# A change to a kernel

A Trainium2 kernel in Tile. Each change is traced through the code before it is run; then its result is given, and at the end why.

## The inputs

From the reference program:

~~~python
D_MODEL = 1024
BATCH = 1
SEQ = 512
DEPTH = 2
DEC_BATCH = 8
DEC_SEQ = 8
PAST_LEN = 2048
PAGE_SIZE = 128
N_META = 16
D_FF = 2816
SSD_HEADS = 8
SSD_HEAD_DIM = 64
SSD_INNER = SSD_HEADS * SSD_HEAD_DIM
SSD_GROUPS = 2
SSD_STATE = 64
SSD_CONV = 4
SSD_CONV_DIM = SSD_INNER + 2 * SSD_GROUPS * SSD_STATE
CHUNK = 128
SB_HEADS = 8
SB_HEAD_DIM = 64
SB_WIDTH = SB_HEADS * SB_HEAD_DIM
BLOCK_Q = 128
D_MIX = SSD_INNER + SB_WIDTH
IN_COLS = SSD_INNER + SSD_CONV_DIM + SSD_HEADS + 3 * SB_WIDTH
EPS = 1e-6
kernel_name = 'hymba_ssd_stickbreaking_macaron_step'
~~~

The reference program's inputs, by name, type and shape:

~~~text
x_prompt: float32 [1, 512, 1024]
x_sample: float32 [8, 8, 1024]
cache_k: float32 [2, 160, 128, 8, 64]
cache_v: float32 [2, 160, 128, 8, 64]
state_ssm: float32 [2, 8, 8, 64, 64]
state_conv: float32 [2, 8, 3, 768]
page_table: int32 [8, 16]
meta_tokens: float32 [16, 1024]
norm_ffn1: float32 [2, 1024]
ffn1_w_gu: float32 [2, 1024, 5632]
ffn1_w_down: float32 [2, 2816, 1024]
norm_mix: float32 [2, 1024]
w_in: float32 [2, 1024, 2824]
conv_w: float32 [2, 4, 768]
conv_b: float32 [2, 768]
dt_bias: float32 [2, 8]
A_log: float32 [2, 8]
D_skip: float32 [2, 8]
ssd_norm: float32 [2, 512]
q_norm: float32 [2, 64]
k_norm: float32 [2, 64]
sb_bias: float32 [2, 8]
sb_out_norm: float32 [2, 512]
w_out: float32 [2, 1024, 1024]
norm_ffn2: float32 [2, 1024]
ffn2_w_gu: float32 [2, 1024, 5632]
ffn2_w_down: float32 [2, 2816, 1024]
~~~

## The kernel

This version passes the check below. Parts that the changes do not touch are left out, as marked.

~~~python
from contextlib import ExitStack, contextmanager, nullcontext
import numpy as np
import concourse.bass as bass
import concourse.tile as tile
from concourse import mybir
F32 = mybir.dt.float32
F32R = mybir.dt.float32r
BF16 = mybir.dt.bfloat16
I32 = mybir.dt.int32
AF = mybir.ActivationFunctionType
ALU = mybir.AluOpType
PSUM = bass.MemoryType.PSUM
DRAM = bass.MemoryType.DRAM
D = 1024
KD = 8
DFF = 2816
NTOK = 592
NPHYS = 160
BIG = -30000.0
FAR = -1e20
CHUNKS = [(0, 16), (16, 128), (144, 128), (272, 128), (400, 128), (528, 64)]
def const_arrays():
# ... lines 23 to 31 left out
    same = q64[:, None] // 8 == q64[None, :] // 8
# ... lines 33 to 38 left out
    sm = np.zeros((128, 8))
# ... lines 40 to 53 left out
    same = q64[:, None] // 8 == q64[None, :] // 8
# ... lines 55 to 72 left out
def pack(d):
    off, o = {}, 0
    for k, v in d.items():
        off[k] = (o, v.shape[1])
        o += v.shape[1]
    return off, np.ascontiguousarray(np.concatenate(list(d.values()), 1))
ORDER = "dts conv k z scan kfin vout P0-8 P8-10 P10-12 mix newk tail kout xload".split()
PRI = {"gemm": 508, "scan": 0, "kfin": 1140, "newk": 2458, "dts": 0, "gemm:k": 0, "gemm:conv": 199, "gemm:wo": 693, "tail": 799, "gemm:z": 1391}
UNIT = {
# ... lines 82 to 88 left out
class Kern:
    def __init__(self, tc, ctx, I, O, CA, CM):
        self.tc, self.nc, self.I, self.O = tc, tc.nc, I, O
        self.CA, self.CM = CA, CM
        pool = lambda name, bufs, **kw: ctx.enter_context(tc.tile_pool(name=name, bufs=bufs, **kw))
        self.cp = pool("cp", 1)
        self.ap = pool("ap", 14)
        self.xp = pool("xp", 1)
        self.hp_ = pool("xh", 16)
        self.wp = pool("wp", 3)
        self.tp = pool("tp", 6)
        self.kv = pool("kv", 2)
        self.sm = pool("sm", 2)
# ... lines 102 to 107 left out
    def cst(self, shape, name, dt=F32):
        return self.cp.tile(shape, dt, name=name)
    def act(self, name, shape=None, dt=F32):
        return self.ap.tile(shape or [128, NTOK], dt, name=name, tag="a")
    def tmp(self, name, shape=None, dt=F32):
        return self.tp.tile(shape or [128, 620], dt, name=name, tag="t")
    XTAGS = ["dec", "dec", "hx", "hx", "e2", "xd", "xe", "yt"]
    def hidden(self, name):
        self.nh = (getattr(self, "nh", 0) + 1) % 16
        if self.nh < 2:
            return self.kv.tile([128, NTOK], F32R, name=name, tag="kn", bufs=6)
        return self.ap.tile([128, NTOK], F32R, name=name, tag="a")
    def ssd(self, name, shape, tag=None):
        tag = tag or name
        return self.xp.tile(shape, F32, name=name, tag=tag, bufs=self.XTAGS.count(tag))
    def xtiles(self):
        self.X = [self.xp.tile([128, NTOK], F32, name=f"x{k}", tag=t, bufs=self.XTAGS.count(t))
                  for k, t in enumerate(self.XTAGS)]
    def half(self, name, dt=F32R, shape=None):
        return self.hp_.tile(shape or [128, NTOK], dt, name=name, tag="xh")
    def small(self, name, shape, dt=F32, bufs=None):
        return self.sm.tile(shape, dt, name=name, tag=name, bufs=bufs)
    WIDE, NARROW, PAST = ("g", "pm", "g", "pm", "g", "sc"), ("g",), ("sc", "pw", "po")
    def bank(self, name, shape=None, cycle=None):
        cycle = cycle or self.cycle
        self.turn += 1
        tag = cycle[self.turn % len(cycle)]
        pool = {"g": self.pg, "pm": self.pm}.get(tag, self.pq)
        return pool.tile(shape or [128, 512], F32, name=name, tag=tag)
    def pair(self, name, cycle=None):
        return [self.bank(f"{name}{h}", None, cycle) for h in range(2)]
    def own(self, tag, shape):
        return self.pq.tile(shape, F32, name=tag, tag=tag)
    def mis(self, shape, name="mis"):
        return self.pm.tile(shape, F32, name=name, tag="pm")
    @contextmanager
    def together(self, after=()):
        self.grp, self.after = [], list(after)
        yield
        g, self.grp = self.grp, None
        sync, order = (mybir.DependencyInfo(c, mybir.DependencyReason.DATA)
# ... lines 149 to 151 left out
        for i in made[self.seen:]:
            for o in i.outs:
                ap = getattr(o, "bass_ap", None)
                if ap is not None and i.name not in names:
                    self.writers.setdefault(ap.tensor.name, []).append(i.name)
        self.seen = len(made)
        first = g[0]
        of = lambda i: [a.bass_ap.tensor.name for a in i.ins if getattr(a, "bass_ap", None) is not None]
        own = set(of(first))
        need = [w for t in dict.fromkeys(t for i in g[1:] for t in of(i)) if t not in own for w in self.writers.get(t, [])[-8:]]
        for w in dict.fromkeys(need):
            self.tc.add_manual_dep(first, w, sync, reason="together")
        for i in self.after:
            self.tc.add_manual_dep(first, i.name, order, reason="together")
        for x, y in zip(g, g[1:]):
            self.tc.add_manual_dep(y, x.name, order, reason="together")
    def mm(self, *a, **k):
        if not self.grp:
            i = self.nc.tensor.matmul(*a, **k).ins
        else:
            with self.tc.high_priority(100000):
                i = self.nc.tensor.matmul(*a, **k).ins
        if self.grp is not None:
            self.grp.append(i)
        return i
    def cols(self, c0, n):
        self.c0, self.n = c0, n
        self.c1 = c0 + 2 * n
    def hv(self, t):
        return t[:, self.c0:self.c1].rearrange("p (a n) -> p a n", a=2)
    def each(self, ps, t):
        tv = self.hv(t)
        return [(ps[h][:, 0:self.n], tv[:, h, :]) for h in range(2)]
    def times_r(self, ps, t, P=128):
        tv, rv = self.hv(t), self.hv(self.R)
        for h in range(2):
            self.nc.vector.tensor_tensor(tv[0:P, h, :], ps[h][0:P, 0:self.n], rv[0:P, h, :], ALU.mult)
    def setup(self):
        nc, I = self.nc, self.I
# ... lines 191 to 210 left out
        nc, I = self.nc, self.I
# ... lines 212 to 228 left out
    def setup_rest(self):
        nc, I = self.nc, self.I
# ... lines 231 to 248 left out
        nc.vector.tensor_copy(d2[0:8, 0:128].rearrange("p (h d) -> p h d", h=2),
                              dk[0:8, 0:2].unsqueeze(2).to_broadcast([8, 2, 64]))
        dpt = self.mis([128, 8], "dpt")
        nc.tensor.transpose(dpt, d2[0:8, 0:128], self.ident[0:8, 0:8])
        self.dcol = self.cst([128, 8], "dcol")
        nc.vector.tensor_copy(self.dcol, dpt)
        self.hp = self.cst([128, 48], "hp")
        for i, nm in enumerate(("dt_bias", "A_log", "sb_bias")):
            nc.sync.dma_start(self.hp[:, i * 16:(i + 1) * 16],
                              I[nm].rearrange("l h -> (l h)").partition_broadcast(128))
# ... lines 259 to 287 left out
        nc.vector.tensor_copy(vf, ptv)
        nc.vector.tensor_scalar(kf, kf, 128.0, self.c_koff, ALU.mult, ALU.add)
        nc.vector.tensor_scalar(vf, vf, 128.0, self.c_voff, ALU.mult, ALU.add)
        nc.vector.tensor_scalar(kf, kf, 0.5, None, ALU.mult)
        nc.vector.tensor_scalar(vf, vf, 0.5, None, ALU.mult)
        self.kidx, self.vidx = [], []
        for l in range(2):
            ki = self.cst([128, 8, 8], f"ki{l}", I32)
            nc.vector.scalar_tensor_tensor(ki, kf.unsqueeze(2).to_broadcast([128, 8, 8]), float(l * NPHYS * 64),
                                           self.c_kt16[:, 0:8].unsqueeze(1).to_broadcast([128, 8, 8]),
                                           ALU.add, ALU.add)
            vi = self.cst([128, 32, 2], f"vi{l}", I32)
            nc.vector.scalar_tensor_tensor(vi, vf.unsqueeze(2).to_broadcast([128, 32, 2]), float(l * NPHYS * 64),
                                           self.c_kt16[:, 0:2].unsqueeze(1).to_broadcast([128, 32, 2]),
                                           ALU.add, ALU.add)
            self.kidx.append(ki)
            self.vidx.append(vi)
# ... lines 305 to 321 left out
    def pcl(self, nm, l, k):
        c, per = self.pcol[nm]
        c += l * per + k
        return self.par[:, c:c + 1]
    def load_x(self):
        nc, I = self.nc, self.I
        self.xtiles()
        src = [(I["meta_tokens"], 16, 0)]
        xp = I["x_prompt"][0]
# ... lines 331 to 333 left out
        toks = [(self.kv.tile([128, 1024], F32, name="xt", tag="kn", bufs=6), n, c) for _, n, c in src]
# ... lines 335 to 339 left out
        for k in range(KD):
            ps = self.pair("xps")
            for t, n, c in toks:
                o = ps[0][:, c:c + n] if c < 400 else ps[1][:, c - 400:c - 400 + n]
                nc.tensor.transpose(o, t[0:n, k * 128:k * 128 + 128], self.ident[0:n, 0:n])
            nc.vector.tensor_copy(self.X[k][:, 0:400], ps[0][:, 0:400])
            nc.scalar.activation(self.X[k][:, 400:592], ps[1][:, 0:192], AF.Copy)
            if k == 0:
                self.split0 = self.split(self.raw0, 4, 0)
            self.norm_tile(k, "norm_ffn1", 0, nc.gpsimd if k in (1, 3, 5) else nc.vector,
                           None if k % 2 else nc.gpsimd)
    def store_y(self, h):
        nc = self.nc
        for b in range(5):
            n = 128 if b < 4 else 64
            c = 16 + 128 * b
            ps = self.bank("yps", None, self.PAST)
            for k in range(4):
                nc.tensor.transpose(ps[0:n, k * 128:k * 128 + 128], self.X[4 * h + k][:, c:c + n], self.ident)
            dst = self.O["y_prompt"][0, b * 128:(b + 1) * 128, :] if b < 4 else \
                self.O["y_sample"].rearrange("b t d -> (b t) d")
            y = self.tmp("y", [128, 512])
            if b % 2:
                nc.scalar.activation(y[0:n, :], ps[0:n, :], AF.Copy)
            else:
                nc.vector.tensor_copy(y[0:n, :], ps[0:n, :])
            nc.sync.dma_start(dst[:, h * 512:(h + 1) * 512], y[0:n, :])
    def split_f(self, src, k):
        nc = self.nc
        a, b = self.c0, self.c1
        self.XH[k], self.XL[k] = self.half("mh"), self.half("ml")
        nc.scalar.activation(self.XH[k][:, a:b], src[:, a:b], AF.Copy)
        nc.vector.tensor_tensor(self.XL[k][:, a:b], src[:, a:b], self.XH[k][:, a:b].bitcast(F32), ALU.subtract)
    def norm_tile(self, k, nm, l, eng=None, sqeng=None):
        nc = self.nc
        a, b = self.c0, self.c1
        x = self.X[k]
        gain = self.pcl(nm, l, k)
        self.XH[k], self.XL[k] = self.half("xh"), self.half("xl")
        nc.scalar.activation(self.XH[k][:, a:b], x[:, a:b], AF.Copy, scale=gain)
        nc.vector.scalar_tensor_tensor(self.XL[k][:, a:b], x[:, a:b], gain, self.XH[k][:, a:b].bitcast(F32),
                                       ALU.mult, ALU.subtract)
        sq = self.tmp("sq")
        if sqeng:
            sqeng.tensor_tensor(sq[:, a:b], x[:, a:b], x[:, a:b], ALU.mult)
        else:
            nc.scalar.activation(sq[:, a:b], x[:, a:b], AF.Square)
        if k == 0:
            self.acc = sq
        elif k == KD - 1:
            self.sq = sq
        else:
            (eng or nc.vector).tensor_tensor(self.acc[:, a:b], self.acc[:, a:b], sq[:, a:b], ALU.add)
    def groups(self):
        return [self.c0 + 128 * i for i in range(4)] + [self.c1 - 128]
    def sums(self, A, B, x, w, t, sel):
        n = self.c1 - self.c0 - 512
        for p, c, m in ((A, self.c0, 512), (B, self.c0 + 512, n)):
            self.nc.tensor.matmul(p[w * x:w * x + w, 0:m], sel, t[:, c:c + m], start=True, stop=True)
            yield
    def by_token(self, A, B, wait):
        nc = self.nc
        n = self.c1 - self.c0
        s = self.tmp("sums")
        nc.scalar.activation(s[:, 0:512], A, AF.Copy)
        nc.scalar.activation(s[:, 512:n], B[:, 0:n - 512], AF.Copy)
        for _ in range(wait):
            yield
        for i in range(4):
            nc.tensor.transpose(A[:, 128 * i:128 * i + 128], s[:, 128 * i:128 * i + 128], self.ident)
            yield
        nc.tensor.transpose(B, s[:, n - 128:n], self.ident)
        yield
    def tok(self, nm, dt=F32, n=8, bufs=1):
        return self.small(nm, [128, 5, 8], dt, bufs)[:, :, 0:n]
    def gather_sums(self, A, B, n, w):
        nc = self.nc
        v = self.tok("rv", n=n)
        pA, pB = A.rearrange("p (g c) -> p g c", c=128), B.unsqueeze(1)
        for p, o in ((pA, v[:, 0:4]), (pB, v[:, 4:5])):
            if w:
                u = p[:, :, ::w]
                k = 128 // w
                s = self.tok("rs", n=4)[:, 0:p.shape[1]]
                nc.vector.tensor_copy(s[:, :, 0:k], u)
                while k > n:
                    k //= 2
                    d = o if k == n else s[:, :, 0:k]
                    nc.vector.tensor_tensor(d, s[:, :, 0:2 * k:2], s[:, :, 1:2 * k:2], ALU.add)
            else:
                nc.vector.tensor_copy(o.rearrange("p g (m u) -> p g m u", u=2),
                                      p.rearrange("p g (m c) -> p g m c", c=32)[:, :, :, 0:2])
        return v
    def rsqrt(self, v, n, inv):
        nc = self.nc
        y, w, hi, lo = self.tok("ry", n=n), self.tok("rw", n=n), self.tok("rhi", F32R, n), self.tok("rlo", F32R, n)
        nc.vector.tensor_scalar(v, v, inv, 1e-6, ALU.mult, ALU.add)
        nc.vector.tensor_scalar(y.bitcast(I32), v.bitcast(I32), -0.5, float(0x5f3759df), ALU.mult, ALU.add)
        for _ in range(3):
            nc.vector.tensor_tensor(w, y, y, ALU.mult)
            nc.vector.scalar_tensor_tensor(w, w, -0.5, v, ALU.mult, ALU.mult)
            nc.vector.scalar_tensor_tensor(y, w, 1.5, y, ALU.add, ALU.mult)
        nc.vector.tensor_copy(hi, y)
        nc.vector.tensor_tensor(lo, y, hi.bitcast(F32), ALU.subtract)
        return y, (hi, lo, y)
    def spread(self, out, r, i, j, w):
        n = 128 // w
        parts, one = (r[0:2], self.identr) if w == 1 else (r[2:3], self.ident)
        for x, part in enumerate(parts):
            for u in range(w):
                self.mm(out[n * u:n * u + n], part[:, i, j + u:j + u + 1].to_broadcast([128, n]), one,
                        start=(x == 0), stop=(x == len(parts) - 1), skip_group_check=True)
            yield
    def spread_all(self, r, j, w, A, B):
        for i in range(4):
            yield from self.spread(A[:, 128 * i:128 * i + 128], r, i, j, w)
        yield from self.spread(B, r, 4, j, w)
    def both(self, A, B, t):
        a, b = self.c0, self.c1
        return [(A, t[:, a:a + 512]), (B[:, 128 - (b - a - 512):128], t[:, a + 512:b])]
    def factor(self, squares, inv, wait):
        nc = self.nc
        R = self.R = self.cp.tile([128, NTOK], F32, name="R", tag="R")
        rt = self.rt = self.small("rt", [128, 5, 1], bufs=1)
        def flow():
            for _ in range(wait[0]):
                yield
            A, B = self.own("po", [128, 512]), self.own("pw", [128, 128])
            w = 128 // len(squares)
            for x, s in enumerate(squares):
                yield from self.sums(A, B, x, w, s, self.c_ones.to_broadcast([128, w]))
            yield from self.by_token(A, B, wait[1])
            y, r = self.rsqrt(self.gather_sums(A, B, 1, w), 1, inv)
            nc.vector.tensor_copy(rt, y)
            for _ in range(wait[2]):
                yield
            yield from self.spread_all(r, 0, 1, A, B)
            for p, o in self.both(A, B, R):
                nc.scalar.activation(o, p, AF.Copy)
            self.hold = False
        self.hold = True
        self.flows.append(flow())
    def norm_end(self):
        self.factor([self.acc, self.sq], 1.0 / D, (8, 0, 20))
        self.acc = self.sq = None
    def raw(self, src, r0, nk, c0, ncol):
        t = self.wp.tile([128, 4, 256], F32, name="raw", tag="raw", bufs=3)
        self.nc.sync.dma_start(t[:, 0:nk, 0:ncol],
                               src[r0:r0 + nk * 128, c0:c0 + ncol].rearrange("(k p) c -> p k c", p=128))
        return t
    def split(self, t, nk, j):
        nc = self.nc
        hi = self.wp.tile([128, 4, 128], F32R, name="whi", tag="whi", bufs=3)
        lo = self.wp.tile([128, 4, 128], F32R, name="wlo", tag="wlo", bufs=3)
        s = t[:, 0:nk, j * 128:(j + 1) * 128]
        nc.scalar.activation(hi[:, 0:nk], s, AF.Copy)
        nc.vector.tensor_tensor(lo[:, 0:nk], s, hi[:, 0:nk].bitcast(F32), ALU.subtract)
        return hi, lo
    def mm3(self, ps, hi, lo, nk, XH, XL, first, last):
        nc = self.nc
        for h in range(2):
            for k in range(nk):
                for i, (w, x) in enumerate(((hi, XH[k]), (hi, XL[k]), (lo, XH[k]))):
                    nc.tensor.matmul(ps[h][:, 0:self.n], w[:, k, :], self.hv(x)[:, h, :],
                                     start=(first and k == 0 and i == 0),
                                     stop=(last and k == nk - 1 and i == 2))
                    self.step()
    def step(self):
        for f in list(self.flows):
            if next(f, self) is self:
                self.flows.remove(f)
    def drain(self):
        while self.flows:
            self.step()
    def ahead(self, what=None, unit=None):
        if not self.p0:
            return nullcontext()
        now = self.tc.cur_priority - self.p0
        u = UNIT.get(f"{what or self.gn}{unit}") if unit is not None else None
        if u is not None:
            return self.tc.high_priority(now - u)
        if what and unit is not None:
            return nullcontext()
        d = PRI.get(what) if what else PRI.get("gemm:" + self.gn, PRI["gemm"])
        return nullcontext() if d is None else self.tc.high_priority(max(0, now - d))
    def gemm(self, src, r0, nk, c0, XH, XL, done, wide=2):
        kcs = []
        k = 0
        while k < nk:
            n = min(4, nk - k)
            kcs.append((k, n))
            k += n
        raws = {}
# ... lines 533 to 536 left out
        def part(k, n, m, ps):
            if k not in raws:
                raws[k] = self.raw0 or self.raw(src, r0 + k * 128, n, c0, wide * 128)
                self.raw0 = None
            with self.ahead(None, base + m):
                hi, lo = self.split0 or self.split(raws[k], n, m)
                self.split0 = None
            self.mm3(ps, hi, lo, n, XH[k:], XL[k:], k == 0, k + n == nk)
        wait = self.wait_done
        for m in range(wide):
            ps = self.pair("g")
            for k, n in kcs:
                part(k, n, m, ps)
            wait.append((done, m, ps))
            if not self.hold:
                with self.ahead(None, base + m):
                    for f, i, p in wait:
                        f(i, p)
                wait.clear()
    def ffn(self, wgu, wdn, after, between=None):
        nc = self.nc
        a, b = self.c0, self.c1
        R = self.R
        XH, XL = list(self.XH), list(self.XL)
        for j0, nj in ((0, 8), (8, 8), (16, 6)):
            HH, HL, gs = [], [], []
            def gate(m, ps):
                g = self.tmp("gs")
                self.times_r(ps, g)
                nc.scalar.activation(g[:, a:b], g[:, a:b], AF.Silu)
                gs.append(g)
            def up(m, ps):
                u = self.tmp("us")
                self.times_r(ps, u)
                nc.vector.tensor_tensor(u[:, a:b], u[:, a:b], gs.pop(0)[:, a:b], ALU.mult)
                hh, hl = self.hidden("hh"), self.hidden("hl")
                nc.scalar.activation(hh[:, a:b], u[:, a:b], AF.Copy)
                nc.vector.tensor_tensor(hl[:, a:b], u[:, a:b], hh[:, a:b].bitcast(F32), ALU.subtract)
                HH.append(hh)
                HL.append(hl)
# ... lines 577 to 580 left out
            for mp in range(4):
                def down(mi, ps):
                    x = self.X[2 * mp + mi]
                    for p, v in self.each(ps, x):
                        nc.vector.scalar_tensor_tensor(v, p, 0.5, v, ALU.mult, ALU.add)
                    if j0 == 16:
                        after(2 * mp + mi)
# ... lines 588 to 590 left out
    def mixer(self, l):
        nc, I, O = self.nc, self.I, self.O
        win = I["w_in"][l]
        R = self.R
        XH, XL = list(self.XH), list(self.XL)
        spill = self.dr.tile([KD, 128, NTOK], F32, name=f"spill{l}")
# ... lines 597 to 599 left out
        S = {}
# ... lines 601 to 607 left out
        OT = q
        c0 = self.c0, self.n
        c1 = (16, 288) if l == 1 else c0
        def heads_k():
            S["k"] = self.heads(win, 1800, "k")
        def gate():
            self.cols(*c1)
            self.gate_in(win)
            self.cols(*c0)
        def mix():
            self.cols(*c1)
            self.gates()
            self.mix_ssd()
            self.cols(*c0)
        def xload():
            self.xtiles()
            for k in range(KD):
                nc.sync.dma_start(self.X[k], spill[k])
        steps = {"dts": lambda: self.dts(win), "conv": lambda: self.conv(win), "scan": self.scan,
                 "k": heads_k, "z": gate,
                 "kfin": lambda: self.head_norm(S["k"], "k_norm", ("g",)), "vout": self.v_out,
                 "mix": mix, "kout": lambda: self.k_out(S["k"]), "xload": xload,
                 "tail": lambda: self.prompt_tail(q, S["k"]), "newk": lambda: self.new_keys(q, S["k"])}
        for st in ORDER:
            self.gn = st
            with self.ahead(st if st[0] != "P" else "prompt"):
                if st[0] == "P":
                    self.prompt_attn(q, S["k"], OT, *[int(x) for x in st[1:].split("-")])
                else:
                    steps[st]()
        self.gn = "wo"
        self.cols(*c1)
        wo = I["w_out"][l]
        def odone(m, ps):
            x = self.X[m]
            for p, v in self.each(ps, x):
                nc.vector.tensor_tensor(v, p, v, ALU.add)
        MH, ML = list(self.XH), list(self.XL)
        for mp in range(4):
            self.gemm(wo, 0, 4, mp * 256, MH, ML, lambda m, ps: odone(2 * mp + m, ps))
        nc.vector.tensor_tensor(self.oP, self.oP, self.tn, ALU.mult)
        nc.vector.tensor_tensor(self.oP, self.oP, self.on, ALU.add)
        for m in range(4):
            nc.vector.tensor_copy(OT[m][:, 512:528], self.tail[:, m, :])
            nc.vector.tensor_copy(OT[m][:, 528:592], self.oP[:, m, :])
        self.p0 = None
        self.cycle = self.WIDE
        self.mix_sb(OT)
        MH, ML = list(self.XH), list(self.XL)
        def last(m, ps):
            t = self.tmp("ot")
            self.times_r(ps, t)
            x = self.X[m]
            a, b = self.c0, self.c1
            nc.vector.tensor_tensor(x[:, a:b], x[:, a:b], t[:, a:b], ALU.add)
            self.norm_tile(m, "norm_ffn2", l, nc.gpsimd)
        for mp in range(4):
            self.gemm(wo, 512, 4, mp * 256, MH[4:], ML[4:], lambda m, ps, mp=mp: last(2 * mp + m, ps))
        self.norm_end()
    def queries(self, win):
        nc, l = self.nc, self.l
        q = []
        g = self.pcl("q_norm", l, 0)
        A, B = self.own("sc", [128, 512]), self.own("pw", [128, 512])
        wait = (0, 16, 20)
        def flow(m, s):
            for _ in range(wait[0]):
                yield
            yield from self.sums(A, B, m, 32, s, self.c_half)
            if m < 3:
                return
            yield from self.by_token(A, B[:, 0:128], wait[1])
            v = self.gather_sums(A, B[:, 0:128], 8, 0)
            rt2 = self.tok("rt2", n=1)
            nc.vector.tensor_tensor(rt2, self.rt, self.rt, ALU.mult)
            nc.vector.tensor_tensor(v, v, rt2.to_broadcast([128, 5, 8]), ALU.mult)
            y, r = self.rsqrt(v, 8, 1.0 / 64)
            self.r8, self.nr8 = (self.small(n, [128, 5, 8], bufs=1) for n in ("r8", "nr8"))
            for _ in range(wait[2]):
                yield
            hb = B.rearrange("p (m t) -> p m t", m=4)
            for i in range(4):
                yield from self.spread(hb[:, i], r, 4, 2 * i, 2)
            nc.vector.tensor_scalar(self.r8, y, 0.125, None, ALU.mult)
            nc.vector.tensor_scalar(self.nr8, y, -0.125, None, ALU.mult)
            self.qs, self.qt = self.small("qs", [128, 4, 64], bufs=1), self.small("qt", [128, 4, 32], bufs=1)
            for i in range(4):
                nc.vector.tensor_tensor(self.qs[:, i], q[i][:, 528:592], hb[:, i, 64:128], ALU.mult)
            qd = self.dr.tile([128, 256], F32, name=f"qd{l}")
            nc.sync.dma_start(qd, self.qs.rearrange("p m t -> p (m t)"))
            self.rep = self.cp.tile([128, 4, 4, 64], F32, name="rep", tag="rep")
            for a in range(4):
                nc.sync.dma_start(self.rep[32 * a:32 * a + 32].rearrange("p b m t -> p b (m t)"),
                                  qd.rearrange("(b p) x -> p b x", p=32))
            for i in range(4):
                nc.vector.tensor_tensor(self.qt[:, i], q[i][:, 496:528], hb[:, i, 32:64], ALU.mult)
        def done(m, ps):
            t, s = self.act("q"), self.tmp("hsq")
            for (p, v), (_, w), h in zip(self.each(ps, t), self.each(ps, s), range(2)):
                nc.scalar.activation(w, p, AF.Square)
                nc.vector.scalar_tensor_tensor(v, p, g, self.hv(self.R)[:, h, :], ALU.mult, ALU.mult)
            q.append(t)
            self.flows.append(flow(len(q) - 1, s))
        for p in range(2):
            self.gemm(win, 0, 8, 1288 + p * 256, self.XH, self.XL, done)
        return q
    def heads(self, win, c0, nm):
        T = []
        def done(m, ps):
            t = self.act(nm)
            self.times_r(ps, t)
            T.append(t)
        for p in range(2):
            self.gemm(win, 0, 8, c0 + p * 256, self.XH, self.XL, done)
        return T
    def head_norm(self, T, gain, cycle):
        nc = self.nc
        A, B = self.bank("ss", None, cycle), self.bank("ss", None, cycle)
        a, b = self.c0, self.c1
        run = lambda g: [None for _ in g]
        for m, t in enumerate(T):
            s = self.tmp("hsq")
            nc.scalar.activation(s[:, a:b], t[:, a:b], AF.Square)
            run(self.sums(A, B, m, 32, s, self.c_half))
        run(self.by_token(A, B[:, 0:128], 0))
        _, r = self.rsqrt(self.gather_sums(A, B[:, 0:128], 8, 0), 8, 1.0 / 64)
        g = self.pcl(gain, self.l, 0)
        B = self.bank("hb", [128, 4, 128], cycle)
        for m in range(4):
            A = self.bank("hb", None, cycle)
            with self.together():
                run(self.spread_all(r, 2 * m, 2, A, B[:, m]))
            for p, v in self.both(A, B[:, m], T[m]):
                nc.vector.scalar_tensor_tensor(v, v, g, p, ALU.mult, ALU.mult)
    def tok_major(self, tiles, c, n, out):
        nc = self.nc
        ps = self.bank("tm")
        for m in range(4):
            nc.tensor.transpose(ps[0:n, m * 128:(m + 1) * 128], tiles[m][:, c:c + n], self.ident)
        nc.scalar.activation(out[0:n, :], ps[0:n, :], AF.Copy)
    def kv_dst(self, nm, b):
        if b < 5:
            n = 128 if b < 4 else 16
            return self.O[nm + "_prompt"][self.l, 0, b * 128:b * 128 + n].rearrange("t h d -> t (h d)"), b * 128, n
        return self.O[nm + "_sample"][self.l].rearrange("b t h d -> (b t) (h d)"), 528, 64
    def k_out(self, k):
        for b in range(6):
            dst, c, n = self.kv_dst("k", b)
            t = self.tmp("ko", [128, 512])
            self.tok_major(k, c, n, t)
            self.nc.sync.dma_start(dst, t[0:n, :])
    def values(self, win):
        nc, l = self.nc, self.l
        ps = [self.bank("v") for _ in range(5)]
        for kp in range(4):
            t = self.wp.tile([128, 4, 256], F32, name="raw", tag="raw", bufs=3)
            tv = t.rearrange("p a b -> p (a b)").rearrange("p (k c) -> p k c", k=2)
            nc.sync.dma_start(tv, win[kp * 256:kp * 256 + 256, 2312:2824].rearrange("(k p) c -> p k c", p=128))
            for u in range(2):
                k = 2 * kp + u
                hi, lo = self.split(t[:, 2 * u:2 * u + 2].rearrange("p a b -> p (a b)").rearrange("p (x c) -> p x c", c=128), 4, 0)
                for i, (w, x) in enumerate(((hi, self.XH[k]), (hi, self.XL[k]), (lo, self.XH[k]))):
                    for c, t0 in enumerate(self.groups()):
                        nc.tensor.matmul(ps[c], x[:, t0:t0 + 128], w.rearrange("p x c -> p (x c)"), start=(k == 0 and i == 0),
                                         stop=(k == 7 and i == 2))
                        self.step()
        self.vd = self.dr.tile([NTOK, 512], F32, name=f"vd{l}")
        for c in range(5):
# ... lines 776 to 781 left out
            for b in (c,) if c < 4 else (4, 5):
                dst, t0, n = self.kv_dst("v", b)
                r = t0 - self.groups()[c]
                nc.sync.dma_start(dst, v[r:r + n])
    def v_out(self):
        self.V = []
        for b in range(6):
            _, t0, n = self.kv_dst("v", b)
            t = self.half("vk", F32, [128, 512])
            self.nc.sync.dma_start(t[0:n, :], self.vd[t0:t0 + n])
            self.V.append(t)
    def conv(self, win):
        nc, R, l, I, O = self.nc, self.R, self.l, self.I, self.O
# ... lines 795 to 805 left out
        def done(m, ps):
            j = len(self.XC)
            u = self.tmp("u")
            nc.vector.memset(u[:, 0:3], 0.0)
# ... lines 810 to 820 left out
            for t in range(1, 4):
                nc.vector.scalar_tensor_tensor(acc[:, 0:616], u[:, t:t + 616], w[t], acc[:, 0:616],
                                               ALU.mult, ALU.add)
            nc.scalar.activation(u[:, 0:616], acc[:, 0:616], AF.Sigmoid)
            xc = self.act("xc")
# ... lines 826 to 840 left out
    def dts(self, win):
# ... lines 842 to 852 left out
        for k in range(KD):
            for i, x in enumerate((self.XH[k], self.XL[k])):
                for h in range(2):
                    nc.tensor.matmul(ps[h][0:40, 0:self.n], wt[k // 4][:, k % 4, :], self.hv(x)[:, h, :],
# ... lines 857 to 860 left out
        nc.vector.memset(pt, 0.0)
        for c, (t0, L) in enumerate(CHUNKS):
            nc.tensor.matmul(pt[0:L, c, :], df[0:40, t0:t0 + L], self.c_dsel[0:40, :], start=True, stop=True)
        sm = lambda n: self.small(n, [128, 6, 8], bufs=1)
        x, e, t, t2, p, self.dt, self.dA = (sm(n) for n in ("dx", "de", "dtn", "dt2", "dp", "dtv", "dA"))
        bc = lambda a: a.unsqueeze(1).to_broadcast([128, 6, 8])
        nc.vector.tensor_tensor(x, pt, bc(self.hp[:, l * 8:l * 8 + 8]), ALU.add)
        nc.vector.scalar_tensor_tensor(e, x, -1.0, x, ALU.mult, ALU.max)
        nc.scalar.activation(e, e, AF.Exp, scale=-1.0)
        nc.vector.tensor_scalar(t, e, 2.0, None, ALU.add)
        nc.vector.reciprocal(t, t)
        nc.vector.tensor_tensor(t, t, e, ALU.mult)
        nc.vector.tensor_tensor(t2, t, t, ALU.mult)
        nc.vector.tensor_scalar(p, t2, 1.0 / 15, None, ALU.mult)
        for c in (13, 11, 9, 7, 5, 3):
            nc.vector.scalar_tensor_tensor(p, p, 1.0 / c, t2, ALU.add, ALU.mult)
        nc.vector.scalar_tensor_tensor(p, p, 1.0, t, ALU.add, ALU.mult)
        nc.vector.tensor_scalar(x, x, 0.0, None, ALU.max)
        nc.vector.scalar_tensor_tensor(self.dt, p, 2.0, x, ALU.mult, ALU.add)
        nc.vector.tensor_tensor(self.dA, self.dt, bc(self.nA[:, l * 8:l * 8 + 8]), ALU.mult)
        self.dAr = [self.small(n, [128, 6, 8], F32R, bufs=1) for n in ("dAh", "dAl")]
        nc.vector.tensor_copy(self.dAr[0], self.dA)
        nc.vector.tensor_tensor(self.dAr[1], self.dA, self.dAr[0].bitcast(F32), ALU.subtract)
    def scan(self):
        nc, l, I, O = self.nc, self.l, self.I, self.O
        hT = self.small("hT", [128, 256], bufs=1)
        for c, (t0, L) in enumerate(CHUNKS):
            with self.ahead("scan", c):
                self.chunk(c, t0, L, hT)
            if c == 4:
                ps = self.mis([128, 2, 128], "hps")
# ... lines 892 to 899 left out
    def chunk(self, c, t0, L, hT):
        nc, l, I, O = self.nc, self.l, self.I, self.O
        XC = self.XC
# ... lines 903 to 913 left out
        else:
            nc.tensor.matmul(pc[:, 8:16], self.c_ones[0:L].to_broadcast([L, 128]), dA, start=True, stop=True)
        csn = self.small("csn", [128, 8])
        te = self.small("te", [128, 8])
        nc.vector.tensor_scalar(csn[0:L], pc[0:L, 0:8], -1.0, None, ALU.mult)
        nc.vector.tensor_tensor(te[0:L], pc[0:L, 8:16], csn[0:L], ALU.add)
        nc.scalar.activation(te[0:L], te[0:L], AF.Exp)
        if not smp:
# ... lines 922 to 924 left out
        if c > 0:
            pe = self.mis([128, 4, 128], "pe")
            with self.together():
                for j in range(4):
                    for u in range(2):
                        self.mm(pe[64 * u:64 * u + 64, j, 0:L], self.dA[0:L, c, 2 * j + u:2 * j + u + 1].to_broadcast([L, 64]),
                                tri, start=True, stop=True, skip_group_check=True)
            nc.scalar.activation(E2[:, :, 0:L], pe[:, :, 0:L], AF.Exp)
        dec = []
        for g in range(2):
            pd = self.mis([128, 4, L], "pd")
            nc.tensor.matmul(pd[0:L], self.m_id[0:L, 0:L], msk.unsqueeze(1).to_broadcast([L, 4, L]), start=True, stop=False)
            for h in range(4):
                for x, d in enumerate(self.dAr):
                    nc.tensor.matmul(pd[0:L, h, :], d[0:L, c, 4 * g + h:4 * g + h + 1].to_broadcast([L, L]), trir,
                                     start=False, stop=(h == 3 and x == 1))
            d = self.ssd("dec", [128, 4, L])
# ... lines 942 to 945 left out
        for g in range(2):
            nc.scalar.copy(cb[64 * g:64 * g + 64, g, 0:L], XC[5][64 * g:64 * g + 64, t0:t0 + L])
        pS = self.mis([128, 2, L], "pS")
        nc.tensor.matmul(pS[0:L], XC[4][:, t0:t0 + L], cb[:, :, 0:L], start=True, stop=True)
        for g in range(2):
            nc.vector.tensor_tensor(dec[g][0:L], dec[g][0:L], pS[0:L, g, :].unsqueeze(1).to_broadcast([L, 4, L]), ALU.mult)
        px = self.mis([128, 8, 64], "px")
        for j in range(4):
            nc.tensor.transpose(px[0:L, 2 * j:2 * j + 2, :].rearrange("p a d -> p (a d)"), XC[j][:, t0:t0 + L], self.ident)
        xd = self.ssd("xd", [128, 8, 64])
        nc.vector.tensor_tensor(xd[0:L], px[0:L], dt.unsqueeze(2).to_broadcast([L, 8, 64]), ALU.mult)
        xe = self.ssd("xe", [128, 8, 64])
        nc.vector.tensor_tensor(xe[0:L], xd[0:L], te[0:L].unsqueeze(2).to_broadcast([L, 8, 64]), ALU.mult)
        nc.tensor.transpose(pB[0:L, :], XC[4][:, t0:t0 + L], self.ident)
        bt = self.small("bt", [128, 128], bufs=1)
        nc.vector.tensor_copy(bt[0:L], pB[0:L])
# ... lines 962 to 977 left out
        elif not smp:
            nc.vector.tensor_tensor(yt[:, :, 0:L], yt[:, :, 0:L], pY[:, :, 0:L], ALU.add)
        else:
            yt = self.ssd("yt", [128, 4, 128])
# ... lines 982 to 984 left out
            nc.vector.tensor_tensor(gb(E2), pg(pO), gb(E2), ALU.mult)
            nc.vector.tensor_tensor(yt[:, :, 0:L], yt[:, :, 0:L], E2[:, :, 0:L], ALU.add)
        if not smp:
            pt2 = self.mis([128, 256], "pst")
# ... lines 989 to 994 left out
            else:
                for g in range(2):
                    hg = hT[64 * g:64 * g + 64, :].rearrange("p (h d) -> p h d", h=4)
                    nc.vector.tensor_tensor(hg, hg, cd[64 * g:64 * g + 64, 4 * g:4 * g + 4].unsqueeze(2).to_broadcast([64, 4, 64]), ALU.mult)
                nc.vector.tensor_tensor(hT, hT, pt2, ALU.add)
        for j in range(4):
            nc.vector.scalar_tensor_tensor(XC[j][:, t0:t0 + L], XC[j][:, t0:t0 + L], self.dcol[:, 4 * l + j:4 * l + j + 1],
                                           yt[:, j, 0:L], ALU.mult, ALU.add)
    def sample_state(self, pO, cb, E2, bt, xe):
        nc, l, I, O = self.nc, self.l, self.I, self.O
        bm = []
        for g in range(2):
            t = self.ssd("bm", [64, 8, 64], "dec")
            nc.vector.tensor_tensor(t, bt[0:64, 64 * g:64 * g + 64].unsqueeze(1).to_broadcast([64, 8, 64]),
                                    self.c_seqm[0:64, :].unsqueeze(2).to_broadcast([64, 8, 64]), ALU.mult)
            bm.append(t)
        Ev = E2.rearrange("p (g b) t -> p b g t", g=2)
        for s2 in range(4):
# ... lines 1013 to 1017 left out
            for s in range(2):
                t0 = 8 * (2 * s2 + s)
                ph = self.mis([128, 2, 128], "ph")
                for b in range(2):
# ... lines 1022 to 1024 left out
                for b in range(2):
                    nc.tensor.matmul(pO[:, b, :, t0:t0 + 8], hs[:, b, :], cb[:, :, t0:t0 + 8], start=True, stop=True)
            pq = self.mis([128, 4, 2, 64], "pq")
            with self.together():
# ... lines 1029 to 1031 left out
            for s in range(2):
                t0 = 8 * (2 * s2 + s)
                cde = Ev[:, :, :, t0 + 7]
                nc.vector.tensor_tensor(H0[:, s], H0[:, s], cde.unsqueeze(3).to_broadcast([128, 2, 2, 64]), ALU.mult)
                nc.vector.tensor_tensor(H0[:, s], H0[:, s], pq[:, :, s, :].rearrange("p (g b) n -> p b g n", g=2), ALU.add)
                dst = O["ssm_sample"][l, 2 * s2 + s].rearrange("(g b a) p n -> (a p) g b n", g=2, b=2)
                for g in range(2):
                    nc.sync.dma_start(dst[:, g], H0[:, s, :, g, :])
    def normed(self, tiles, groups, gains, inv, k0):
        nc = self.nc
        a, b, n = self.c0, self.c1, self.n
        ng = len(groups)
        A, B = self.mis([128, 512], "gs"), self.mis([128, 128], "gs")
        run = lambda g: [None for _ in g]
        for m in range(4):
            s = self.tmp("gsq")
            nc.scalar.activation(s[:, a:b], tiles[m][:, a:b], AF.Square)
            run(self.sums(A, B, m, 32, s, self.c_ones.to_broadcast([128, 32])))
        run(self.by_token(A, B, 0))
        _, r = self.rsqrt(self.gather_sums(A, B, ng, 32), ng, inv)
        for g, grp in enumerate(groups):
            A, B = self.mis([128, 512], "gb"), self.mis([128, 128], "gb")
# ... lines 1054 to 1059 left out
    def gate_in(self, win):
        nc = self.nc
        a, b = self.c0, self.c1
        self.zd = self.dr.tile([4, 128, NTOK], F32, name=f"zd{self.l}")
        n = [0]
        def done(m, ps):
            z, s = self.tmp("zi"), self.tmp("zsg")
            self.times_r(ps, z)
            nc.scalar.activation(s[:, a:b], z[:, a:b], AF.Sigmoid)
            nc.vector.tensor_tensor(z[:, a:b], z[:, a:b], s[:, a:b], ALU.mult)
            nc.sync.dma_start(self.zd[n[0]][:, a:b], z[:, a:b])
            n[0] += 1
        for p in range(2):
            self.gemm(win, 0, 8, p * 256, self.XH, self.XL, done)
    def gates(self):
        nc = self.nc
        a, b = self.c0, self.c1
        for m in range(4):
            y = self.XC[m]
            z = self.tmp("z", [128, NTOK])
            nc.sync.dma_start(z[:, a:b], self.zd[m][:, a:b])
            nc.vector.tensor_tensor(y[:, a:b], y[:, a:b], z[:, a:b], ALU.mult)
    def mix_ssd(self):
        self.normed(self.XC, [(0, 1), (2, 3)], lambda m: self.pcl("ssd_norm", self.l, m), 1.0 / 256, 0)
    def mix_sb(self, OT):
        nc = self.nc
        a, b, n = self.c0, self.c1, self.n
        sq = []
        for m, t in enumerate(OT):
            gain = self.pcl("sb_out_norm", self.l, m)
            self.XH[4 + m], self.XL[4 + m] = self.half("mh"), self.half("ml")
# ... lines 1091 to 1097 left out
    def sigmoids(self, be, st, z, bias, nbias):
        nc = self.nc
        nc.scalar.activation(be, z, AF.Sigmoid, scale=0.125, bias=bias)
        nc.scalar.activation(st, z, AF.Sigmoid, scale=-0.125, bias=nbias)
    def stay(self, st, rows, a, b):
        sv = st[0:rows, a + 1:b][:, ::-1]
        self.nc.vector.tensor_tensor_scan(sv, sv, self.zero[0:rows].to_broadcast([rows, b - a - 1]), 1.0, ALU.mult, ALU.add)
    def prompt_attn(self, q, k, OT, i0, i1):
        for i in range(i0, i1):
            with self.ahead("prompt", i):
                rest = self.pair_blocks(q, k, OT, i // 3, ((3,), (2, 0), (1,))[i % 3], i)
            if i > i0:
                with self.ahead("prompt", i - 1):
                    todo()
            todo = rest
        with self.ahead("prompt", i1 - 1):
            todo()
    def pair_blocks(self, q, k, OT, m, blocks, i):
# ... lines 1116 to 1131 left out
        be = []
# ... lines 1133 to 1143 left out
        def rest():
            wt = []
            for hp in range(2):
# ... lines 1147 to 1149 left out
                w = self.kv.tile([128, 512], F32, name="wp", tag="wp", bufs=2)
# ... lines 1151 to 1164 left out
    def prompt_tail(self, q, k):
        nc, l, V = self.nc, self.l, self.V
        self.tail = self.small("tail", [128, 4, 16], bufs=1)
        for hp in range(2):
# ... lines 1169 to 1187 left out
            wt = self.kv.tile([128, 512], F32, name="wp", tag="wp", bufs=2)
# ... lines 1189 to 1203 left out
    def new_keys(self, q, k):
# ... lines 1205 to 1208 left out
        for hp in range(2):
            z = self.bank("zn", [64, 4, 64], ("pm",))
            r0 = 64 * hp
            nc.tensor.matmul(z, self.m_id[r0:r0 + 64, r0:r0 + 64],
                             self.m_n8s[r0:r0 + 64, :].unsqueeze(1).to_broadcast([64, 4, 64]),
                             start=True, stop=False, skip_group_check=True)
            with self.together():
                for m in range(4):
                    self.mm(z[:, m, :], self.qs[r0:r0 + 64, m, :], k[m][r0:r0 + 64, 528:592],
                            start=False, stop=(m == 3), skip_group_check=True)
            nc.vector.tensor_tensor(zv[:, hp], z, bv[:, hp].unsqueeze(2).to_broadcast([64, 4, 64]), ALU.add)
        be = self.act("ben", [64, 8, 64])
        st = self.act("stn", [64, 8, 64])
        nc.scalar.activation(be, zs, AF.Sigmoid, scale=0.125)
        nc.scalar.activation(st, zs, AF.Sigmoid, scale=-0.125)
        for h in range(8):
            sv = st[:, h, 1:64][:, ::-1]
            nc.vector.tensor_tensor_scan(sv, sv, self.zero[0:64].to_broadcast([64, 63]), 1.0, ALU.mult, ALU.add)
        nc.vector.tensor_tensor(be[:, :, 0:63], be[:, :, 0:63], st[:, :, 1:64], ALU.mult)
        tot = self.small("totn", [64, 8], bufs=1)
        nc.vector.tensor_tensor(tot, st[:, :, 0], st[:, :, 1], ALU.mult)
        tb = self.act("tb", [64, 8, 64])
        nc.vector.tensor_copy(tb, tot.unsqueeze(2).to_broadcast([64, 8, 64]))
        pt = self.bank("ptn", [128, 4, 64], ("pm",))
        for m in range(4):
# ... lines 1234 to 1236 left out
        self.on = self.small("on", [128, 4, 64], bufs=1)
# ... lines 1238 to 1241 left out
        wt = self.kv.tile([128, 512], F32, name="wp", tag="wp", bufs=2)
# ... lines 1243 to 1250 left out
    def past(self):
        self.oP = self.cp.tile([128, 4, 64], F32, name="oP", tag="oP")
# ... lines 1253 to 1263 left out
    def past_scores(self, s):
# ... lines 1265 to 1269 left out
        be = [self.kv.tile([128, 512], F32, name="pbe", tag="pb", bufs=4) for _ in range(2)]
        st = [self.kv.tile([128, 512], F32, name="pst", tag="pb", bufs=4) for _ in range(2)]
        for half in range(2):
            sc = self.own("sc", [128, 2, 256])
            for tb in range(2):
                kns, kts = [], []
                for u in range(2):
                    kn = self.kv.tile([128, 1024], F32, name="kn", tag="kn", bufs=6)
# ... lines 1278 to 1281 left out
                for quad in range(2):
                    kt = self.kv.tile([128, 4, 8, 32], F32, name="kt", tag="kt")
# ... lines 1284 to 1300 left out
    def past_weights(self, s, be, st):
# ... lines 1302 to 1317 left out
        for quad in range(2):
# ... lines 1319 to 1324 left out
            wt = self.kv.tile([128, 4, 16, 8], F32, name="wt", tag="wt")
# ... lines 1326 to 1329 left out
    def past_values(self, s, wts):
        nc, l = self.nc, self.l
        po = self.own("po", [128, 512])
        for e in range(2):
            for a2 in range(2):
                vs = []
                for a in (2 * a2, 2 * a2 + 1):
                    v = self.kv.tile([128, 2, 512], F32, name="v", tag="kn", bufs=6)
# ... lines 1338 to 1351 left out
        nc.vector.tensor_tensor(ob.rearrange("p (h d) -> p h d", h=4), po[:, 0:256].rearrange("p (h d) -> p h d", h=4),
                                self.c_mko.unsqueeze(2).to_broadcast([128, 4, 64]), ALU.mult)
        pf = po[:, 256:288].rearrange("p (i u q) -> p i u q", i=2, u=2)
        for i in range(2):
            nc.tensor.matmul(pf[:, i], ob[:, i * 128:(i + 1) * 128], self.c_sel16, start=True, stop=True)
        nc.vector.tensor_copy(self.oP[:, :, 8 * s:8 * s + 8].rearrange("p (u i) q -> p i u q", u=2), pf)
    def run(self):
        I = self.I
# ... lines 1360 to 1370 left out
_INS = ["x_prompt", "x_sample", "cache_k", "cache_v", "state_ssm", "state_conv", "page_table", "meta_tokens",
# ... lines 1372 to 1374 left out
_OUTS = [("y_prompt", (1, 512, 1024)), ("y_sample", (8, 8, 1024)), ("k_prompt", (2, 1, 528, 8, 64)),
# ... lines 1376 to 1378 left out
def build(nc, inputs):
    arrays, I, O = {}, {}, {}
    CA, CM = pack(const_arrays()), pack(mask_arrays())
    given = {k: np.ascontiguousarray(inputs[k]) for k in _INS}
    given["c_const"], given["c_mask"] = CA[1], CM[1]
    for name, a in given.items():
        arrays["in_" + name] = a
        I[name] = nc.dram_tensor("in_" + name, a.shape, mybir.dt.from_np(a.dtype), kind="ExternalInput").ap()
    for name, shape in _OUTS:
        O[name] = nc.dram_tensor("out_" + name, shape, F32, kind="ExternalOutput").ap()
    with tile.TileContext(nc, schedule_with_timeline_sim=True) as tc:
        with ExitStack() as ctx:
            Kern(tc, ctx, I, O, CA, CM).run()
    return arrays
def kernel(**inputs):
    import concourse.bacc as bacc
    from concourse.bass_utils import run_bass_kernel_spmd
    nc = bacc.Bacc("TRN2", target_bir_lowering=False, num_devices=1)
    arrays = build(nc, inputs)
    r = run_bass_kernel_spmd(nc, [arrays], core_ids=[0])
    return tuple(r.results[0]["out_" + name] for name, _ in _OUTS)
~~~

## The check

Each version is built for the chip and then run in the instruction-level simulator with its race detector on. The run must end, and the outputs must be finite and agree with the reference within bounds. A version can fail by a data race, a semaphore race, a deadlock, NaN or inf, wrong values, a read of memory that it has not written, or a refusal by the build. The simulator fills memory that was never written with NaN and refuses most reads of bytes that still belong to an earlier tile. Tile gives a tile its slot at its first write; tiles of one tag take their slots in the order in which the code first writes them, while other ready work may be reordered; a deadlock over slots is found when the kernel is built. The race detector takes semaphore waits and drains, with what follows from them, as order. Queue order serves between TensorE's matmuls and transposes, except in the row-tile case below; on another engine it does not order a compute instruction's write after an earlier compute instruction's read, whatever the distance. It also counts as data races, when nothing orders them, two engines on one PSUM bank and 32-partition quadrant, reads included; two matmuls from different row tiles of one tiling mode into one bank and quadrant; and two Pool instructions in which different Q7 cores both read or both write the same 16 partitions, the cores being counted from each operand's start partition. A wait on an engine's compute instruction covers its earlier compute instructions. Most reads of SBUF or PSUM bytes last written under another tensor's name are refused, padding included.

## Change 1, to the kernel above

~~~diff
--- before.py
+++ after.py
@@ -397,6 +397,11 @@
         for p, c, m in ((A, self.c0, 512), (B, self.c0 + 512, n)):
             self.nc.tensor.matmul(p[w * x:w * x + w, 0:m], sel, t[:, c:c + m], start=True, stop=True)
             yield
+    def token_sums(self, out, squares, sel):
+        for i, t0 in enumerate(self.groups()):
+            for x, t in enumerate(squares):
+                self.nc.tensor.matmul(out[:, i], t[:, t0:t0 + 128], sel, start=(x == 0), stop=(x == len(squares) - 1))
+                yield
     def by_token(self, A, B, wait):
         nc = self.nc
         n = self.c1 - self.c0
@@ -414,7 +419,7 @@
         return self.small(nm, [128, 5, 8], dt, bufs)[:, :, 0:n]
     def gather_sums(self, A, B, n, w):
         nc = self.nc
-        v = self.tok("rv", n=n)
+        v = self.tok("rg", n=n)
         pA, pB = A.rearrange("p (g c) -> p g c", c=128), B.unsqueeze(1)
         for p, o in ((pA, v[:, 0:4]), (pB, v[:, 4:5])):
             if w:
@@ -433,7 +438,8 @@
     def rsqrt(self, v, n, inv):
         nc = self.nc
         y, w, hi, lo = self.tok("ry", n=n), self.tok("rw", n=n), self.tok("rhi", F32R, n), self.tok("rlo", F32R, n)
-        nc.vector.tensor_scalar(v, v, inv, 1e-6, ALU.mult, ALU.add)
+        s, v = v, self.tok("rv", n=n)
+        nc.vector.tensor_scalar(v, s, inv, 1e-6, ALU.mult, ALU.add)
         nc.vector.tensor_scalar(y.bitcast(I32), v.bitcast(I32), -0.5, float(0x5f3759df), ALU.mult, ALU.add)
         for _ in range(3):
             nc.vector.tensor_tensor(w, y, y, ALU.mult)
@@ -465,11 +471,9 @@
             for _ in range(wait[0]):
                 yield
             A, B = self.own("po", [128, 512]), self.own("pw", [128, 128])
-            w = 128 // len(squares)
-            for x, s in enumerate(squares):
-                yield from self.sums(A, B, x, w, s, self.c_ones.to_broadcast([128, w]))
-            yield from self.by_token(A, B, wait[1])
-            y, r = self.rsqrt(self.gather_sums(A, B, 1, w), 1, inv)
+            P = B[:, 0:5].unsqueeze(2)
+            yield from self.token_sums(P, squares, self.c_ones)
+            y, r = self.rsqrt(P, 1, inv)
             nc.vector.tensor_copy(rt, y)
             for _ in range(wait[2]):
                 yield
@@ -673,14 +677,13 @@
         def flow(m, s):
             for _ in range(wait[0]):
                 yield
-            yield from self.sums(A, B, m, 32, s, self.c_half)
+            P = A[:, 0:40].rearrange("p (g h) -> p g h", g=5)
+            yield from self.token_sums(P[:, :, 2 * m:2 * m + 2], [s], self.c_half[:, 0:2])
             if m < 3:
                 return
-            yield from self.by_token(A, B[:, 0:128], wait[1])
-            v = self.gather_sums(A, B[:, 0:128], 8, 0)
-            rt2 = self.tok("rt2", n=1)
+            rt2, v = self.tok("rt2", n=1), self.tok("rq")
             nc.vector.tensor_tensor(rt2, self.rt, self.rt, ALU.mult)
-            nc.vector.tensor_tensor(v, v, rt2.to_broadcast([128, 5, 8]), ALU.mult)
+            nc.vector.tensor_tensor(v, P, rt2.to_broadcast([128, 5, 8]), ALU.mult)
             y, r = self.rsqrt(v, 8, 1.0 / 64)
             self.r8, self.nr8 = (self.small(n, [128, 5, 8], bufs=1) for n in ("r8", "nr8"))
             for _ in range(wait[2]):
~~~

### Trace

1. Hunks in order.
 - `token_sums`: new TensorE helper. It takes 128-token slices of `squares` as stationary and `sel` as moving, and writes `out[:, i]`.
 - `gather_sums`: its result moves from tag "rv" to "rg".
 - `rsqrt`: the scaled value goes to a fresh "rv"; the input `s` is only read.
 - `factor`: `sums`, `by_token` and `gather_sums` go. `P = B[:, 0:5].unsqueeze(2)` in PSUM tag "pw" is filled and read directly. `A` ("po") is now first written by `spread_all`.
 - `queries`: `P` is 40 columns of `A` ("sc"), two per group for each m. `v` is a new tag "rq", and `B` ("pw") is first written by the spreads.

2. Shapes in `factor`. With c0=0, n=296, c1=592, `groups()` gives 0, 128, 256, 384, 464. The stationary operand is [128 features, 128 tokens], and moving `c_ones` is one column: `self.c_ones.to_broadcast([128, w])` and `self.c_ones[0:L].to_broadcast([L, 128])` both stretch a single column. The output is [128 tokens, 1], matching `P[:, i]`. For c0=16, n=288 the starts are 16, 144, 272, 400, 464, and the last slice ends at 592. The squares are written over a:b in `norm_tile`, so no slice reaches unwritten columns 592 to 619. The removed path transposed the same five windows, the last at n-128, so group 4 keeps its meaning for `spread(B, r, 4, j, w)`.

3. Do the start flags destroy sums? For i=0 with two squares: x=0 start, x=1 stop, both into column 0. Then i=1 starts and clears the bits of the bank. The Trainium skill's page on PSUM says a start clears bits and not data, and column 0 gets no further accumulation. At i=4 the same holds. With i outer and x inner no two groups are open in bank B. The flow yields between x=0 and x=1, but what then runs writes the "g" pair, not this bank. Four squares would work alike. The sums equal the old ones, where `gather_sums` took every w-th column and added pairs.

4. Is the read of `P` legal and ordered? `tensor_scalar(v, s, inv, 1e-6, ...)` reads fp32 PSUM [128,5,1] into SBUF [128,5,1], and VectorE may read PSUM. All five columns were written under tile B's name. The later spreads overwrite B after this VectorE read; r itself derives from v, so TensorE waits for a result later than that read. No bank conflict arises. `A` is wholly written by four 128-column spreads before `both` reads it, and `both` reads B after its spread covered all 128 columns.

5. `queries` columns. For m=0, i=0 the output is `P[:, 0, 0:2]`, bank columns 0 and 1; for m=3, i=4 it is columns 38 and 39. The four flows fill all 40. Old code picked `[:, :, :, 0:2]` of each 32-wide block produced by `c_half`, so the first two columns of `c_half` are the two head sums, and head index 2m+u is unchanged. The construction of `c_half` is left out; its use as an unexpanded 32-column stationary operand fits a plain slice. Old partition blocks 32m gave different column tiles; now each output covers all partitions, and the stationary slices span all 128 partitions as well, so no row tile issue arises.

6. Can flow 3 read P before flow 2 wrote its part? `step` advances flows in list order. If all four were appended at once, each round issues flow 0, 1, 2, 3 for group i, so five rounds issue all 20 before flow 3 resumes. If they were appended apart, the earlier ones are further on. The order holds.

7. Operands of `tensor_tensor(v, P, rt2...)`: one PSUM input [128,5,8] and one SBUF input broadcast from [128,5,1]. `rt2` is written just before from `self.rt`. `self.rt` is copied from y in `factor` before hold turns False, and `done` runs only after that. `rsqrt(v, 8, ...)` reads "rq" and writes "rv": different tiles, no self alias. `head_norm` and `normed` pass "rg" likewise; every part is written by the two loop passes.

8. Yield counts, since `hold` gates `done`. Old norm factor: 8 + 4 + 5 + 20 + 10 = 47 yields, ended by the 48th step. New: 8 + 10 + 20 + 10 = 48, ended by the 49th. A gemm column block with nk=8 makes 2·8·3 = 48 steps. So the first block's `done` now slips past block m=1. Does this change values? `wait` keeps (done, m, ps), and both are called in order at the end of m=1, inside the same gemm, so closures over `gs`, `q` and `T` see the same sequence. `down` closes over `mp` late, but hold is already False there. `last` binds `mp=mp`.

9. Does that slip deadlock the "g" slots? The buffer count is left out. If the second pair must wait for the first, it waits for `times_r` or `scalar_tensor_tensor` on the first pair, which need R. R needs only the spreads and two activations, none of which reads the second pair. Those can be scheduled while the blocked matmul waits. First writes within one tag keep order; po, pw, g, R and t are different tags, and no cycle is seen. In the left-out `mix_sb` call the count changes too, and the same argument holds.

10. Slot order of "pw". In `factor`, B is now first written by `token_sums`. In `queries`, B's first write moves from flow 0 to the spreads of flow 3, still after `factor` has finished with its own. `A` in "sc" keeps its first writer at flow 0. Square tiles in "t" live until group 4's last matmul; held blocks take no "t" tile before `done`, so six slots do not cycle with them. Callers in lines left out cannot be judged.

11. Space: two more tags, "rg" and "rq", of 5·8·4 = 160 bytes each. That is small, and the total cannot be formed.

12. Removed order: the ScalarE copies and transposes of `by_token` go with their waits. The direct matmul-to-VectorE edge replaces them, and tile tracking creates it from the access to P.

13. Weighing: no fault is found. The riskiest access is the direct VectorE read of `P` in B followed by spreads over it; the dependence of `r` on `tensor_scalar(v, s, ...)` closes it. Residual doubt lies in the one-step slip of `hold` and in unseen slot counts. The forecast is that the version will pass.

Verdict before the run: it passes the check (chance of passing: 82 in 100).

### Result

The version passed the check.

## Why change 1 passed

A near version deadlocked:

~~~text
DeadlockException: Deadlock detected!
Tile raw_10289 (needed by I-10290, InstDMACopy from kernel.py::491) is waiting for a slot of tag 'raw' (without tag= or offset=, a tile's tag is its name) of pool 'wp' (bufs=3); all of that tag's slots are held by raw_10055, raw_10121, raw_10187.
Tile whi_10089 (needed by I-10091, InstActivation from kernel.py::499) is waiting for a slot of tag 'whi' (without tag= or offset=, a tile's tag is its name) of pool 'wp' (bufs=3); all of that tag's slots are held by whi_10023, whi_10057, whi_9991.
[cut]
~~~

From that version to this one:

~~~diff
--- before.py
+++ after.py
@@ -420,5 +420,5 @@
     def gather_sums(self, A, B, n, w):
         nc = self.nc
-        v = self.tok("rv", n=n)
+        v = self.tok("rg", n=n)
         pA, pB = A.rearrange("p (g c) -> p g c", c=128), B.unsqueeze(1)
         for p, o in ((pA, v[:, 0:4]), (pB, v[:, 4:5])):
~~~

The easiest place to break is `rsqrt(self.gather_sums(...))` in `head_norm` and `normed`. `rsqrt` now opens its own tile, `s, v = v, self.tok("rv", n=n)`. Its first write is `nc.vector.tensor_scalar(v, s, inv, 1e-6, ALU.mult, ALU.add)`, which also reads `s`. `tok` defaults to `bufs=1`, so tag "rv" has one slot.

In this version `gather_sums` takes `self.tok("rg", n=n)`, so the source sits in another tag's slot and the write can proceed. `queries` passes "rq" and `factor` passes PSUM, so neither occupies "rv".

The near version differs only in `v = self.tok("rv", n=n)`. There the source held the sole "rv" slot until its last read. That read is the very instruction needing the slot, a cycle on every schedule. The deadlock is shown. The printed part names only "raw" and "whi" waiters, each with all three slots held; these are likely work backed up behind the stuck norm, since the "rv" line is not among those printed. The rule comes from the stated slot behaviour of Tile together with the code. The earlier kernel was safe because `rsqrt` scaled `v` in place and opened no second "rv" tile.

The direct PSUM reads also hold: each group starts and stops before the read of `P`.

On a chip. No chip run of this version is shown, and a pass in the simulator leaves that open.

The trace in hindsight. Step 7 decides the case: it sees that `rsqrt` reads "rq" or "rg" and writes "rv". It asks only about aliasing, though, and never sets `bufs=1` beside the instruction that both reads the source and first writes "rv". Step 13 then names the PSUM read of `P` as the riskiest access, which is a real but lesser risk. Recounted and correct: 47 yields against 48, 48 steps per block, 40 columns from 20 matmuls, 160 bytes per tag. The pass settles the doubts about the one-step slip of `hold` and the "g" slots for this build. Steps 5, 9 and 10 leaned on left-out lines: the contents of `c_half`, the "g" slot count, and `mix_sb` or other callers.

To carry over. When an in-place update becomes a write to a new tile of a one-slot tag, check every caller's source tag: if the source holds that slot and the first write reads it, the build deadlocks.
